# A change to a kernel

A Trainium2 kernel in raw Bass. Each change is traced through the code before it is run; then its result is given, and at the end why.

## The inputs

From the reference program:

~~~python
D_MODEL = 1024
BATCH = 1
SEQ = 512
DEPTH = 2
N_A = DEPTH // 2
N_B = DEPTH - N_A
GLA_HEADS = 4
GLA_QK = D_MODEL // 2
GLA_V = D_MODEL
GLA_HEAD_K = GLA_QK // GLA_HEADS
GLA_HEAD_V = GLA_V // GLA_HEADS
GATE_RANK = 16
GATE_TAU = 16.0
GLA_CHUNK = 64
GLA_IN = 2 * GLA_QK + 2 * GLA_V + GATE_RANK
SB_HEADS = 16
SB_HEAD_DIM = D_MODEL // SB_HEADS
BLOCK_Q = 128
D_FF = 4 * D_MODEL
DEEPNORM_ALPHA = (2.0 * DEPTH) ** 0.25
DEEPNORM_BETA = (8.0 * DEPTH) ** -0.25
LN_EPS = 1e-5
RMS_EPS = 1e-6
DEPTH_2 = 1
EPS = 1e-6
D_FF_2 = 4 * D_MODEL
M_HEADS = 4
M_DV = D_MODEL // 8
M_DQK = M_DV // 2
M_CONV = 5
M_CHUNK = 128
A_HEADS = 4
A_NOPE = D_MODEL // 8
A_ROPE = D_MODEL // 16
A_DV = D_MODEL // 8
A_DH = A_NOPE + A_ROPE
Q_LORA = D_MODEL // 4
KV_LORA = D_MODEL // 8
ROPE_THETA = 10000.0
Q_BLOCK = 128
M_QK_W = M_HEADS * M_DQK
M_V_W = M_HEADS * M_DV
N_GATES = 4 * M_HEADS
D_MIX = M_HEADS * M_DV + A_HEADS * A_DV
_drawn_inputs = setup_inputs
def setup_inputs(seed=0):
    out = dict(first_inputs(seed))
    for name, value in second_inputs(seed + 1).items():
        if name != "x":
            out[name + "_2"] = value
    return out
def setup_inputs(seed=0):
    import zlib
    import numpy as np
    out = dict(_drawn_inputs(seed))
    spreads = {}
    factors = {'gla_b_a': 5.54,
     'gla_norm_g': 8.0,
     'g_mix_norm_2': 4.28,
     'conv_b_2': 48.615,
     'g_mlstm_out_2': 37.822,
     'g_cq_2': 8.0,
     'g_ckv_2': 8.0,
     'g_q_2': 8.0,
     'g_k_2': 8.0,
     'g_ffn_norm_2': 9.321}
    for name, (base, spread) in spreads.items():
        noise = np.random.default_rng([zlib.crc32(name.encode()), seed]).standard_normal(out[name].shape)
        drawn = base * np.exp(spread * noise) if base else spread * noise
        out[name] = __import__('jax').numpy.asarray(drawn.astype(out[name].dtype))
    for name, factor in factors.items():
        out[name] = (out[name] * factor).astype(out[name].dtype)
    return out
~~~

## The kernel

This version passes the check below. Parts that the changes do not touch are left out, as marked.

~~~python
from contextlib import ExitStack
import numpy as np
import concourse.bass as bass
from concourse import mybir
F32 = mybir.dt.float32
F32R = mybir.dt.float32r
ALU = mybir.AluOpType
ACT = mybir.ActivationFunctionType
AX = mybir.AxisListType
P = 128
D = 1024
T = 512
C = D // P
TT = T // P
FFQ = 4
ALPHA = 4.0 ** 0.25
LN_EPS, RMS_EPS = 1e-5, 1e-6
GH = 4
GC = 64
SH = 16
MH = 4
AH = 4
RAW = 4
TWO_PI = 2 * np.pi
NEG = -1.0e30
ROUND = 12582912.0
_rest = TWO_PI - 6.28125
_mid = float(np.float16(_rest))
TWO_PI_PARTS = (6.28125, _mid, float(np.float32(_rest - _mid)))
MLP_BLOCKS = 2 * FFQ * C
B_GLA = 0
B_GLA_OUT = B_GLA + 25
B_MLP1 = B_GLA_OUT + C
B_SB = B_MLP1 + MLP_BLOCKS
B_SB_OUT = B_SB + 3 * C
B_MLP2 = B_SB_OUT + C
B_MIX = B_MLP2 + MLP_BLOCKS
B_MIX_OUT = B_MIX + 17
B_MLP3 = B_MIX_OUT + C
NB = B_MLP3 + MLP_BLOCKS
# ... lines 41 to 49 left out
NPAR = _n
NPAR1 = _cols["mixer's"][0]
TRI = [0, 512, 1024, 896]
class Steps:
    def __init__(self, semaphore, noted):
        self.semaphore, self.noted, self.count, self.seen = semaphore, noted, 0, set()
    def did(self, instruction, *name):
        instruction.then_inc(self.semaphore, 1)
        self.count += 1
        if name:
            assert name not in self.seen, name
            self.seen.add(name)
            self.noted[name] = self.count
    def __getitem__(self, name):
        name = name if isinstance(name, tuple) else (name,)
        if name not in self.noted and FINAL:
            raise KeyError(name)
        return self.noted.get(name, 1)
FINAL = []
def build(nc, counts, W, X, PAR, POS, Y, STOP=99):
    with ExitStack() as ctx:
        scopes = [ctx]
        def sb(name, shape, dt=F32):
            return scopes[-1].enter_context(nc.sbuf_tensor(name, shape, dt))
        def sem(name):
            return ctx.enter_context(nc.semaphore(name))
# ... lines 76 to 81 left out
        xh = sb("xh", [P, C, T], F32R)
        xl = sb("xl", [P, C, T], F32R)
# ... lines 84 to 161 left out
        banks = ctx.enter_context(nc.psum_tensor("banks", [P, 8, 512], F32))
        gb = [banks[:, k, :] for k in range(2)]
        def pc(name, a=0, b=None, rows=P):
            o, w = _cols[name]
            tile, o = (par, o) if o < NPAR1 else (par2, o - NPAR1)
            return tile[0:rows, o + a:o + (w if b is None else b)]
# ... lines 168 to 177 left out
        bank_free = [sem(f"bank_free{k}") for k in range(2)]
# ... lines 179 to 182 left out
        pe_step = sem("pe_step")
        act_step = sem("act_step")
        dve_step = sem("dve_step")
        PE = Steps(pe_step, counts[0])
        AS = Steps(act_step, counts[1])
        VS = Steps(dve_step, counts[2])
        NBX = B_SB if STOP == 1 else B_MIX if STOP == 2 else NB
        block = ctx.enter_context(nc.Block())
        def evacuated(eng, b):
            eng.wait_ge(bank_free[b % 2], b // 2 + 1)
        @block.sync
        def _(sp):
# ... lines 195 to 212 left out
        def _(pool):
            nc.gpsimd.memset(zero[:, :], 0.0).then_inc(zero_set, 1)
            pool.wait_ge(zero_set, 1)
            def split(b, r, k, first=False):
                pool.wait_ge(loaded[r], (b // RAW + 1) * 16 if isinstance(b, int) else (b - r) * (16 // RAW) + 16)
                if not first:
                    pool.wait_ge(block_done, b - 1)
                nc.gpsimd.tensor_tensor(
                    whi[k][:, :].rearrange("p (a b) -> p a b", b=T), raw[:, r, :].rearrange("p (a b) -> p a b", b=T),
                    zero[:, :].unsqueeze(1).broadcast_to([P, D // T, T]), ALU.add).then_inc(w_hi_done, 1)
                pool.wait_ge(w_hi_done, b + 1)
                nc.gpsimd.tensor_tensor(wlo[k][:, :], raw[:, r, :], whi[k][:, :].bitcast(F32),
                                        ALU.subtract).then_inc(w_ready, 1)
# ... lines 226 to 234 left out
        def _(pe):
            def product(b, k, free, hi, lo, chunk_ready=None, out=None):
                out = gb[k] if out is None else out
                pe.wait_ge(w_ready, b + 1)
                if free is not None:
                    pe.wait_ge(bank_free[k], free)
                for c in range(C):
                    if chunk_ready:
                        pe.wait_ge(dve_step, chunk_ready[c])
                    w = slice(c * P, c * P + P)
                    pe.matmul(out, whi[k][:, w], hi[:, c, :], start=(c == 0), stop=False)
                    pe.matmul(out, wlo[k][:, w], hi[:, c, :], start=False, stop=False)
                    m = pe.matmul(out, whi[k][:, w], lo[:, c, :], start=False, stop=(c == C - 1))
                m.then_inc(block_done, 1)
            def products(b0, n, hi=xh, lo=xl, chunk_ready=None):
                if n % 2:
                    product(b0, b0 % 2, b0 // 2 if b0 >= 2 else None, hi, lo, chunk_ready)
                    b0, n = b0 + 1, n - 1
                if b0 < 2:
                    for b in range(b0, b0 + 2):
                        product(b, b % 2, b // 2 if b >= 2 else None, hi, lo, chunk_ready)
                    b0, n = b0 + 2, n - 2
                with pe.Fori(0, n // 2) as i:
                    for j in range(2):
                        product(i * 2 + (b0 + j), (b0 + j) % 2, i + (b0 + j) // 2, hi, lo, chunk_ready)
            def mlp(b0, u0, chunk_ready):
                for q in range(FFQ):
                    products(b0, C, xh, xl, chunk_ready)
                    b0 += C
                    if q:
                        pe.wait_ge(hidden_ready, u0 + C * q)
                        products(b0, C, hh[(q - 1) % 2], hl[(q - 1) % 2])
                        b0 += C
                pe.wait_ge(hidden_ready, u0 + C * FFQ)
                products(b0, C, hh[(FFQ - 1) % 2], hl[(FFQ - 1) % 2])
            def norm_sums(name, parts):
                for k, part in enumerate(parts):
                    pe.wait_ge(dve_step, VS[name, "part", k])
                    PE.did(pe.matmul(banks[:, 2 + k, :], pc("ones"), part[:, :], start=True, stop=True),
                           name, "sum", k)
            def program(pe):
                products(B_GLA, 25, chunk_ready=[VS["x split", c] for c in range(C)])
                for t in range(TT):
                    for half in range(2):
                        n = 2 * t + half
                        evacuated(pe, B_GLA + 15)
                        evacuated(pe, B_GLA + 16)
                        if n >= 2:
                            pe.wait_ge(act_step, AS["v turned", n - 2])
                        for c in range(4):
                            m = pe.transpose(banks[:, 2 + n % 2, c * P:c * P + P],
                                             g_vT[:, 4 * half + c, t * P:t * P + P], pc("ident"))
                        PE.did(m, "v turned", n)
                for h in range(GH):
                    evacuated(pe, B_GLA)
                    pe.wait_ge(act_step, AS["v turned", 7])
                    if h:
                        pe.wait_ge(act_step, AS["z", h - 1])
# ... lines 293 to 295 left out
                    def turn_o(n):
                        pe.wait_ge(dve_step, VS["o normed", n])
                        if h and n == 4 * h:
                            pe.wait_ge(dve_step, VS["o gated", h - 1, 1])
                        for e in range(2):
                            m = pe.transpose(banks[:, e, (n % 4) * P:(n % 4) * P + P],
                                             g_on[:, n % 2, e * P:e * P + P], pc("ident"))
                        PE.did(m, "o turned", n)
                    for t in range(TT):
                        n = 4 * h + t
                        ts = slice(t * P, t * P + P)
                        pe.wait_ge(dve_step, VS["k end", h])
                        if n >= 1:
                            pe.wait_ge(dve_step, VS["att masked", n - 1])
                            pe.wait_ge(act_step, AS["k turned", n - 1])
                        PE.did(pe.matmul(banks[:, 3, 0:P], g_kd[:, ts], g_qd[:, ts], start=True, stop=True),
                               "att", n)
                        PE.did(pe.transpose(banks[:, 4, 0:P], g_ke[:, ts], pc("ident")), "k turned", n)
                        pe.wait_ge(act_step, AS["k turned", n])
                        if t == 0:
                            pe.wait_ge(act_step, AS["z", h])
# ... lines 317 to 319 left out
                        m = pe.matmul(banks[:, 7, 0:256], g_ket[0:64, n % 2, :], vs[0:64], start=True, stop=True)
                        if t < 3:
                            m = pe.matmul(banks[:, 2, 0:256], g_ket[64:P, n % 2, :], vs[64:P], start=True, stop=True)
                        PE.did(m, "u", n)
                        pe.wait_ge(dve_step, VS["att masked", n])
                        if n >= 2:
                            pe.wait_ge(dve_step, VS["o normed", n - 2])
                        o = banks[:, 5 + n % 2, 0:256]
                        PE.did(pe.matmul(o, g_att[:, n % 2, :], vs, start=True, stop=True, skip_group_check=True))
                        for k in range(2):
                            c = 2 * t + k
                            if c:
                                pe.wait_ge(dve_step, VS["S", h, c])
                                r = slice(64 * k, 64 * k + 64)
                                PE.did(pe.matmul(o[r], g_qd[:, t * P + 64 * k:t * P + 64 * k + 64], g_S[:, c % 2, :],
                                                 start=False, stop=True, skip_group_check=True), "inter", h, c)
                        if t:
                            turn_o(n - 1)
                    turn_o(4 * h + 3)
                pe.wait_ge(dve_step, VS["o gated", GH - 1, 1])
                products(B_GLA_OUT, C, chunk_ready=[VS["mix1 split", c] for c in range(C)])
                norm_sums("ln1", (s1, s2))
                mlp(B_MLP1, 0, [VS["ln1 split", c] for c in range(C)])
                norm_sums("ln2", (s1, s2))
                if STOP > 1:
                    Z = banks[:, 2:5, :].rearrange("p a b -> p (a b)")
                    R = banks[:, 5:8, :].rearrange("p a b -> p (a b)")
                    def project(c, parts):
                        for part in parts:
                            b = B_SB + 3 * c + part
                            pe.wait_ge(bank_free[(b - 1) % 2], (b - 1) // 2 + 1)
                            if part == 0 and c:
                                pe.wait_ge(act_step, AS["sv turned", c - 1])
                            product(b, b % 2, None, xh, xl,
                                    [VS["ln2 split", k] for k in range(C)] if c == 0 else None, gb[0])
                            if part == 2:
                                evacuated(pe, b)
                                for t in range(TT):
                                    m = pe.transpose(gb[0][:, t * P:t * P + P], t_vT[:, c % 2, t * P:t * P + P],
                                                     pc("ident"))
                                PE.did(m, "sv turned", c)
                    def scores(h):
                        r, c = slice(64 * (h % 2), 64 * (h % 2) + 64), h // 2
                        evacuated(pe, B_SB + 3 * c)
                        evacuated(pe, B_SB + 3 * c + 1)
                        if h:
                            pe.wait_ge(dve_step, VS["sb z", h - 1])
                        for i in range(TT):
                            m = pe.matmul(Z[:, TRI[i]:TRI[i] + T - i * P], t_k[r, c % 2, i * P:i * P + P],
                                          t_q[r, c % 2, i * P:T], start=True, stop=True, skip_group_check=True)
                        PE.did(m, "sb z", h)
                    def sums(h):
                        pe.wait_ge(dve_step, VS["sb sp", h])
                        for i in range(TT):
                            for j in range(i, TT):
                                for part, tile in enumerate((t_sh, t_sl)):
                                    m = pe.matmul(R[:, TRI[i] + (j - i) * P:TRI[i] + T - i * P],
                                                  t_one[:, 1 if j == i else 0, :],
                                                  tile[:, TRI[j]:TRI[j] + T - j * P],
                                                  start=(j == i and part == 0), stop=(j == TT - 1 and part == 1),
                                                  skip_group_check=True)
                        PE.did(m, "sb R", h)
                    def outputs(h):
                        r0, c = 64 * (h % 2), h // 2
                        pe.wait_ge(act_step, AS["sb w", h])
                        if h >= 2:
                            pe.wait_ge(dve_step, VS["sb split", c - 1])
                        for i in range(TT):
                            m = pe.matmul(gb[1][r0:r0 + 64, i * P:T], t_v[:, c % 2, i * P + r0:i * P + r0 + 64],
                                          t_e[:, h % 2, TRI[i]:TRI[i] + T - i * P], start=(i == 0), stop=(i == 3),
                                          skip_group_check=True)
                        PE.did(m, "sb o", h)
                    project(0, (0, 1, 2))
                    scores(0)
                    for h in range(SH):
                        c = h // 2 + 1
                        if c < C:
                            project(c, (2,) if h % 2 else (0, 1))
                        if h + 1 < SH:
                            scores(h + 1)
                        sums(h)
                        if h:
                            outputs(h - 1)
                    outputs(SH - 1)
                    pe.wait_ge(dve_step, VS["sb split", C - 1])
                    products(B_SB_OUT, C, t_oh, t_ol)
                    norm_sums("ln3", (s1, s2))
                    mlp(B_MLP2, 32, [VS["ln3 split", c] for c in range(C)])
                    norm_sums("ln4", (s1, s2))
                if STOP > 2:
                    norm_sums("rms1", (s2,))
                    products(B_MIX, 17, chunk_ready=[VS["rms1 split", c] for c in range(C)])
                    mixer_pe(pe)
                    products(B_MIX_OUT, C, chunk_ready=[VS["mix split", c] for c in range(C)])
                    norm_sums("rms2", (s2,))
                    mlp(B_MLP3, 64, [VS["rms2 split", c] for c in range(C)])
            def mixer_pe(pe):
                pe.wait_ge(par2_in, 16)
                evacuated(pe, B_MIX + 6)
                evacuated(pe, B_MIX + 7)
                for t in range(TT):
                    if t >= 2:
                        pe.wait_ge(act_step, AS["mv turned", t - 2])
                    for h in range(MH):
                        m = pe.transpose(banks[:, 2 + t % 2, h * P:h * P + P], m_vT[:, h, t * P:t * P + P], pc("ident"))
                    PE.did(m, "mv turned", t)
                pe.wait_ge(act_step, AS["mv turned", 3])
                for k, (name, tile) in enumerate((("ml G", m_I), ("ml e", m_u))):
                    pe.wait_ge(*((dve_step, VS["ml G"]) if k == 0 else (act_step, AS["ml e"])))
                    for t in range(TT):
                        m = pe.transpose(banks[:, 2 + k, t * 64:t * 64 + 64], tile[:, t * P:t * P + P],
                                         pc("ident", 0, 64, rows=64))
                    PE.did(m, name)
                pe.wait_ge(dve_step, VS["ml cols"])
                pe.wait_ge(dve_step, VS["ml qk", 3])
                Z = banks[:, 2:5, :].rearrange("p a b -> p (a b)")
                for h in range(MH):
# ... lines 437 to 460 left out
                    for t in range(TT):
                        pe.wait_ge(dve_step, VS["ml hn", h])
                        m = pe.transpose(banks[:, 0, t * P:t * P + P], m_hn[:, t, :], pc("ident"))
                    PE.did(m, "ml hT", h)
                pe.wait_ge(dve_step, VS["la sq"])
# ... lines 466 to 499 left out
                    def turn_p(t):
                        n = 4 * h + t
                        pe.wait_ge(dve_step, VS["la p", n])
                        if n >= 2:
                            pe.wait_ge(act_step, AS["la pT", n - 2])
                        for i in range(TT):
                            m = pe.transpose(banks[:, n % 2, i * P:i * P + P], a_p[:, n % 2, i * P:i * P + P],
                                             pc("ident"))
                        PE.did(m, "la pT", n)
# ... lines 509 to 528 left out
        def _(act):
            def last():
                act.wait_ge(act_step, AS.count)
            def bank(b):
                act.wait_ge(block_done, b + 1)
                return gb[b % 2]
            def mlp(b0, u0):
                for q in range(FFQ):
                    b = b0 + (2 * q - 1 if q else 0) * C
                    u = u0 + C * q
                    with act.Fori(0, C // 2) as i:
                        for j in range(2):
                            act.wait_ge(up_squared, i * 2 + (u + j + 1))
                            act.wait_ge(block_done, i * 2 + (b + j + 1))
                            nc.scalar.activation(relu[:, j, :], gb[(b + j) % 2], ACT.Relu).then_inc(relu_done, 1)
            def squares(name, b0=None, normed=None):
                for c in range(C):
                    if b0 is None:
                        act.wait_ge(act_step, AS[normed, "out", c])
                    else:
                        evacuated(act, b0 + c)
                    if c >= 2:
                        act.wait_ge(dve_step, VS[name, "sq added", c - 2])
                    AS.did(nc.scalar.activation(sq[:, c % 2, :], res[:, c, :], ACT.Square), name, "sq", c)
            def norm(name, g, b, eps, center, split):
                act.wait_ge(dve_step, VS[name, "var"])
                AS.did(nc.scalar.activation(rstd[:, :], tmp2[:, 0, :], ACT.Ln, bias=pc(eps)))
                last()
                AS.did(nc.scalar.activation(rstd[:, :], rstd[:, :], ACT.Exp, scale=-0.5), name, "rstd")
                for c in range(C):
                    act.wait_ge(dve_step, VS[name, "scaled", c])
                    if center:
                        AS.did(nc.scalar.activation(res[:, c, :], tmp[:, c % 2, :], ACT.Identity,
                                                    scale=pc(g[0], g[1] + c, g[1] + c + 1),
                                                    bias=pc(b[0], b[1] + c, b[1] + c + 1)), name, "out", c)
                        if split:
                            last()
                            AS.did(nc.scalar.activation(xh[:, c, :], res[:, c, :], ACT.Copy), name, "hi", c)
                    else:
                        AS.did(nc.scalar.activation(tmp2[:, c % 2, :], tmp[:, c % 2, :], ACT.Copy,
                                                    scale=pc(g[0], g[1] + c, g[1] + c + 1)), name, "out", c)
                        last()
                        AS.did(nc.scalar.activation(xh[:, c, :], tmp2[:, c % 2, :], ACT.Copy), name, "hi", c)
            def mixer_act(act):
                act.dma_start(par2[:, :], PAR[:, NPAR1:NPAR]).then_inc(par2_in, 16)
                for t in range(TT):
                    act.wait_ge(pe_step, PE["mv turned", t])
                    AS.did(nc.scalar.activation(m_v[:, t, :, 0:P], banks[:, 2 + t % 2, :].rearrange(
                        "p (h n) -> p h n", n=P), ACT.Copy), "mv turned", t)
# ... lines 578 to 593 left out
                for h in range(MH):
                    for d in range(2):
# ... lines 596 to 598 left out
                        for i in range(TT):
                            G = m_Gc[:, i, 32 * d + h:32 * d + h + 1]
# ... lines 601 to 643 left out
                for h in range(AH):
                    for side in range(2):
# ... lines 646 to 655 left out
                        last()
                        AS.did(nc.scalar.activation(rstd[:, :], rstd[:, :], ACT.Exp, scale=-0.5), "la nrstd", h, side)
                    for t in range(TT):
                        n = 4 * h + t
# ... lines 660 to 662 left out
                        AS.did(nc.scalar.activation(a_p[:, n % 2, :], banks[:, 6 + n % 2, :], ACT.Exp,
                                                    scale=192 ** -0.5, bias=m_dn[:, n % 2:n % 2 + 1],
                                                    accum_out=m_ss[:, n % 2:n % 2 + 1]), "la e", n)
                        last()
                        AS.did(nc.scalar.activation(m_ss[:, 3:4], m_ss[:, n % 2:n % 2 + 1], ACT.Copy), "la l", n)
                        act.wait_ge(pe_step, PE["la pT", n])
                        if h and t == 0:
                            act.wait_ge(pe_step, PE["la out", h - 1])
                        AS.did(nc.scalar.activation(a_pT[:, :, t * P:t * P + P], banks[:, n % 2, :].rearrange(
                            "p (i t) -> p i t", t=P), ACT.Copy), "la pT", n)
            act.wait_ge(par_in, 16)
            for c in range(C):
                act.wait_ge(x_in[c], 16)
                AS.did(nc.scalar.activation(xh[:, c, :], res[:, c, :], ACT.Copy), "x hi", c)
            b = bank(0)
            nc.scalar.activation(g_a1[:, :], b[0:16, :], ACT.Copy).then_inc(bank_free[0], 1)
            for c in range(C):
                evacuated(act, B_GLA + 17 + c)
                if c >= 2:
                    act.wait_ge(dve_step, VS["g silu", c - 2])
                AS.did(nc.scalar.activation(tmp[:, c % 2, :], g_g[:, c, :], ACT.Sigmoid), "g sig", c)
            for n in range(8):
                act.wait_ge(pe_step, PE["v turned", n])
                AS.did(nc.scalar.activation(g_v[:, n // 2, (n % 2) * 512:(n % 2) * 512 + 512], banks[:, 2 + n % 2, :],
                                            ACT.Copy), "v turned", n)
            for h in range(GH):
                act.wait_ge(pe_step, PE["gate", h])
# ... lines 690 to 692 left out
                last()
                AS.did(nc.scalar.activation(g_e[:, :], g_ab[:, :], ACT.Exp, scale=-1.0))
                last()
                AS.did(nc.scalar.activation(g_e[:, :], g_e[:, :], ACT.Ln, bias=pc("one", 0, 1)), "l", h)
                act.wait_ge(dve_step, VS["to end", h])
                bl = g_b[:, :].rearrange("p (n c) -> p n c", c=GC)[:, :, GC - 1]
                AS.did(nc.scalar.activation(tmp[:, 0, :], g_b[:, :], ACT.Exp, scale=1 / 16.0), "eb", h)
                AS.did(nc.scalar.activation(tmp[:, 1, :], g_b[:, :], ACT.Exp, scale=-1 / 16.0), "enb", h)
                AS.did(nc.scalar.activation(tmp2[:, 1, :], tmp2[:, 0, :], ACT.Exp, scale=1 / 16.0), "ee", h)
                if h:
                    act.wait_ge(dve_step, VS["S", h - 1, 7])
                AS.did(nc.scalar.activation(g_dec[:, :], bl, ACT.Exp, scale=1 / 16.0), "dec", h)
                for t in range(TT):
                    n = 4 * h + t
                    act.wait_ge(pe_step, PE["k turned", n])
                    AS.did(nc.scalar.activation(g_ket[:, n % 2, :], banks[:, 4, 0:P], ACT.Copy),
                           "k turned", n)
                    act.wait_ge(pe_step, PE["inter", h, 2 * t + 1])
                    o = banks[:, 5 + n % 2, 0:256]
                    if n >= 2:
                        act.wait_ge(dve_step, VS["o normed", n - 2])
                    AS.did(nc.scalar.activation(g_junk[:, :], o, ACT.Square, accum_out=g_ss[:, 2 * (n % 2):2 * (n % 2) + 1]))
                    last()
                    s = g_ss[:, 2 * (n % 2):2 * (n % 2) + 1]
                    d = g_ss[:, 2 * (n % 2) + 1:2 * (n % 2) + 2]
                    AS.did(nc.scalar.activation(d, s, ACT.Ln, scale=1 / 256.0, bias=pc("rms_eps")))
                    last()
                    AS.did(nc.scalar.activation(d, d, ACT.Exp, scale=-0.5), "o rstd", n)
            squares("ln1", B_GLA_OUT)
            norm("ln1", ("ln", 0), ("ln", 8), "ln_eps", True, True)
            mlp(B_MLP1, 0)
            squares("ln2", B_MLP1 + 7 * C)
            norm("ln2", ("ln", 16), ("ln", 24), "ln_eps", True, STOP > 1)
            if STOP > 1:
                AS.did(nc.scalar.activation(t_one[:, 0, :], pc("one"), ACT.Copy))
                AS.did(nc.scalar.activation(t_one[:, 1, :], pc("tri"), ACT.Copy), "ones split")
                def v_turned(c):
                    act.wait_ge(pe_step, PE["sv turned", c])
                    if c >= 2:
                        act.wait_ge(pe_step, PE["sb o", 2 * c - 3])
                    AS.did(nc.scalar.activation(t_v[:, c % 2, :], gb[0], ACT.Copy), "sv turned", c)
                def softplus(h):
                    e = t_e[:, h % 2, :]
                    act.wait_ge(dve_step, VS["sb m", h])
                    AS.did(nc.scalar.activation(e, e, ACT.Exp))
                    last()
                    AS.did(nc.scalar.activation(e, e, ACT.Ln, bias=pc("one", 0, 1)), "sb l", h)
                v_turned(0)
                softplus(0)
                for h in range(SH):
                    if h + 1 < SH:
                        softplus(h + 1)
                    if h % 2 and h // 2 + 1 < C:
                        v_turned(h // 2 + 1)
                    act.wait_ge(dve_step, VS["sb lw", h])
                    AS.did(nc.scalar.activation(t_e[:, h % 2, :], t_sp[:, h % 2, :], ACT.Exp), "sb w", h)
                squares("ln3", B_SB_OUT)
                norm("ln3", ("ln", 32), ("ln", 40), "ln_eps", True, True)
                mlp(B_MLP2, 32)
                squares("ln4", B_MLP2 + 7 * C)
                norm("ln4", ("ln", 48), ("ln", 56), "ln_eps", True, False)
            if STOP > 2:
                squares("rms1", normed="ln4")
                norm("rms1", ("gmix", 0), None, "rms_eps", False, True)
                mixer_act(act)
                squares("rms2", B_MIX_OUT)
                norm("rms2", ("gffn", 0), None, "rms_eps", False, True)
                mlp(B_MLP3, 64)
        @block.vector
        def _(dve):
            def last():
                dve.wait_ge(dve_step, VS.count)
            def take(dst, b, scale=1.0, bank=None):
                dve.wait_ge(block_done, b + 1)
                nc.vector.tensor_scalar(dst, gb[b % 2] if bank is None else bank, scale, None, ALU.mult).then_inc(bank_free[b % 2], 1)
            def add_residual(name, b0, alpha, sums):
                for c in range(C):
                    b = b0 + c
                    dve.wait_ge(block_done, b + 1)
                    nc.vector.scalar_tensor_tensor(out=res[:, c, :], in0=res[:, c, :], scalar=alpha, in1=gb[b % 2],
                                                   op0=ALU.mult, op1=ALU.add).then_inc(bank_free[b % 2], 1)
                    evacuated(dve, b)
                    if sums:
                        add_sums(name, c, sums)
            def add_sums(name, c, sums):
                if sums == 2:
                    if c == 0:
                        VS.did(nc.vector.tensor_copy(s1[:, :], res[:, c, :]))
                    else:
                        last()
                        VS.did(nc.vector.tensor_tensor(s1[:, :], s1[:, :], res[:, c, :], ALU.add),
                               *((name, "part", 0) if c == C - 1 else ()))
                dve.wait_ge(act_step, AS[name, "sq", c])
                if c == 0:
# ... lines 787 to 790 left out
                if c == C - 1:
                    last()
                    VS.did(nc.vector.tensor_copy(sq[0:1, 0, 0:2], s2[0:1, 0:2]), name, "part", 1 if sums == 2 else 0)
            def norm(name, center, split):
                if center:
                    dve.wait_ge(pe_step, PE[name, "sum", 0])
                    VS.did(nc.vector.tensor_copy(mean[:, :], banks[:, 2, :]))
                    last()
                    VS.did(nc.vector.tensor_tensor(tmp2[:, 1, :], mean[:, :], mean[:, :], ALU.mult))
                    last()
                    dve.wait_ge(pe_step, PE[name, "sum", 1])
                    VS.did(nc.vector.tensor_tensor(tmp2[:, 0, :], banks[:, 3, :], tmp2[:, 1, :], ALU.subtract))
                    last()
                    VS.did(nc.vector.tensor_scalar(tmp2[:, 0, :], tmp2[:, 0, :], 0.0, None, ALU.max), name, "var")
                else:
                    dve.wait_ge(pe_step, PE[name, "sum", 0])
                    VS.did(nc.vector.tensor_copy(tmp2[:, 0, :], banks[:, 2, :]), name, "var")
                def low(c):
                    dve.wait_ge(act_step, AS[name, "hi", c])
                    src = res[:, c, :] if center else tmp2[:, c % 2, :]
                    VS.did(nc.vector.tensor_tensor(xl[:, c, :], src, xh[:, c, :].bitcast(F32), ALU.subtract),
                           name + " split", c)
                dve.wait_ge(act_step, AS[name, "rstd"])
                for c in range(C):
                    if c >= 2:
                        dve.wait_ge(act_step, AS[name, "out", c - 2])
                    if center:
                        VS.did(nc.vector.tensor_tensor(tmp[:, c % 2, :], res[:, c, :], mean[:, :], ALU.subtract))
                        last()
                        VS.did(nc.vector.tensor_tensor(tmp[:, c % 2, :], tmp[:, c % 2, :], rstd[:, :], ALU.mult),
                               name, "scaled", c)
                    else:
                        VS.did(nc.vector.tensor_tensor(tmp[:, c % 2, :], res[:, c, :], rstd[:, :], ALU.mult),
                               name, "scaled", c)
                    if split and c:
                        low(c - 1)
                if split:
                    low(C - 1)
            def split_pair(c):
                dve.wait_ge(pe_step, PE["sb o", 2 * c + 1])
                VS.did(nc.vector.tensor_copy(t_oh[:, c, :], gb[1]))
                last()
                VS.did(nc.vector.tensor_tensor(t_ol[:, c, :], gb[1], t_oh[:, c, :].bitcast(F32), ALU.subtract),
                       "sb split", c)
            def mlp(b0, u0, alpha, name, sums):
                def down(b, first):
                    with dve.Fori(0, C // 2) as i:
                        for j in range(2):
                            dve.wait_ge(block_done, i * 2 + (b + j + 1))
                            r = res[:, bass.ds(i * 2 + j, 1), :].rearrange("p a t -> p (a t)")
                            nc.vector.scalar_tensor_tensor(
                                out=r, in0=r, scalar=alpha if first else 1.0, in1=gb[(b + j) % 2],
                                op0=ALU.mult, op1=ALU.add).then_inc(bank_free[(b + j) % 2], 1)
                for q in range(FFQ):
                    b = b0 + (2 * q - 1 if q else 0) * C
                    u = u0 + C * q
                    with dve.Fori(0, C // 2) as i:
                        for j in range(2):
                            dve.wait_ge(relu_done, i * 2 + (u + j + 1))
                            nc.vector.scalar_tensor_tensor(out=tmp2[:, j, :], in0=gb[(b + j) % 2], scalar=0.0,
                                                           in1=relu[:, j, :], op0=ALU.max,
                                                           op1=ALU.mult).then_inc(bank_free[(b + j) % 2], 1)
                            dve.wait_ge(bank_free[(b + j) % 2], i + ((b + j) // 2 + 1))
                            h = hh[q % 2][:, bass.ds(i * 2 + j, 1), :].rearrange("p a t -> p (a t)")
                            l = hl[q % 2][:, bass.ds(i * 2 + j, 1), :].rearrange("p a t -> p (a t)")
                            nc.vector.tensor_scalar(h, tmp2[:, j, :], 1.0, None, ALU.mult).then_inc(up_squared, 1)
                            dve.wait_ge(up_squared, i * 2 + (u + j + 3))
                            nc.vector.tensor_tensor(l, tmp2[:, j, :], h.bitcast(F32),
                                                    ALU.subtract).then_inc(hidden_ready, 1)
                    if q:
                        down(b + C, q == 1)
                add_residual(name, b0 + 7 * C, 1.0, sums)
            def split_out(c, src):
                last()
                VS.did(nc.vector.tensor_scalar(xh[:, c, :], src, 1.0, None, ALU.mult))
                last()
                VS.did(nc.vector.tensor_tensor(xl[:, c, :], src, xh[:, c, :].bitcast(F32), ALU.subtract),
                       "mix split", c)
            def mixer_dve(dve):
# ... lines 870 to 880 left out
                nc.vector.tensor_copy(m_kpe[:, :], banks[0:64, (B_MIX + 15) % 2, :])\
                    .then_inc(bank_free[(B_MIX + 15) % 2], 1)
                k = (B_MIX + 16) % 2
                dve.wait_ge(block_done, B_MIX + 17)
                VS.did(nc.vector.tensor_copy(m_F[:, :], banks[0:64, k, :]))
                nc.vector.tensor_copy(m_I[:, :], banks[64:P, k, :]).then_inc(bank_free[k], 1)
                last()
                VS.did(nc.vector.tensor_scalar(m_F[:, :], m_F[:, :], pc("bf", rows=64), None, ALU.add), "ml F")
# ... lines 889 to 928 left out
                Z = banks[:, 2:5, :].rearrange("p a b -> p (a b)")[:, 0:1280]
# ... lines 930 to 1030 left out
            for c in range(C):
                dve.wait_ge(act_step, AS["x hi", c])
                VS.did(nc.vector.tensor_tensor(xl[:, c, :], res[:, c, :], xh[:, c, :].bitcast(F32), ALU.subtract),
                       "x split", c)
            for c in range(8):
                take(g_qk[:, c, :], B_GLA + 1 + c)
            for c in range(C):
                take(g_vT[:, c, :], B_GLA + 9 + c)
            for c in range(C):
                take(g_g[:, c, :], B_GLA + 17 + c)
                if c:
                    dve.wait_ge(act_step, AS["g sig", c - 1])
# ... lines 1043 to 1047 left out
            for h in range(GH):
# ... lines 1049 to 1065 left out
                for t in range(TT):
# ... lines 1067 to 1088 left out
                                                                  scalar=g_dec[:, c:c + 1], in1=u, op0=ALU.mult,
                                                                  op1=ALU.add), "S", h, c + 1)
                    VS.noted[("state", n)] = VS.count
                    dve.wait_ge(act_step, AS["o rstd", n])
                    if n >= 2:
                        dve.wait_ge(pe_step, PE["o turned", n - 2])
                    VS.did(nc.vector.tensor_scalar(g_on[:, n % 2, :], banks[:, 5 + n % 2, 0:256],
                                                   g_ss[:, 2 * (n % 2) + 1:2 * (n % 2) + 2], None, ALU.mult),
                           "o normed", n)
                dve.wait_ge(pe_step, PE["o turned", 4 * h + 3])
                for e in range(2):
                    c = 2 * h + e
                    VS.did(nc.vector.scalar_tensor_tensor(out=tmp2[:, e, :], in0=banks[:, e, :],
                                                          scalar=pc("normg", e, e + 1), in1=g_g[:, c, :],
                                                          op0=ALU.mult, op1=ALU.mult), "o gated", h, e)
                    last()
                    VS.did(nc.vector.tensor_scalar(xh[:, c, :], tmp2[:, e, :], 1.0, None, ALU.mult))
                    last()
                    VS.did(nc.vector.tensor_tensor(xl[:, c, :], tmp2[:, e, :], xh[:, c, :].bitcast(F32),
                                                   ALU.subtract), "mix1 split", c)
            add_residual("ln1", B_GLA_OUT, ALPHA, 2)
            norm("ln1", True, True)
            mlp(B_MLP1, 0, ALPHA, "ln2", 2)
            norm("ln2", True, STOP > 1)
            if STOP > 1:
                Z = banks[:, 2:5, :].rearrange("p a b -> p (a b)")[:, 0:1280]
                R = banks[:, 5:8, :].rearrange("p a b -> p (a b)")[:, 0:1280]
                def take_pair(c, parts):
                    for part in parts:
                        if c >= 2:
                            dve.wait_ge(pe_step, PE["sb o" if part == 2 else "sb z", 2 * c - 3])
                        take((t_q, t_k, t_vT)[part][:, c % 2, :], B_SB + 3 * c + part, 0.125 if part == 0 else 1.0,
                             gb[0])
                def take_scores(h):
                    dve.wait_ge(pe_step, PE["sb z", h])
                    VS.did(nc.vector.tensor_copy(t_z[:, h % 2, :], Z), "sb z", h)
                    last()
                    if h >= 2:
                        dve.wait_ge(pe_step, PE["sb o", h - 2])
                    VS.did(nc.vector.tensor_scalar(t_e[:, h % 2, :], t_z[:, h % 2, :], 40.0, None, ALU.min),
                           "sb m", h)
                def diagonal(tile, mask, op):
                    d = tile.rearrange("p (a b) -> p a b", b=256)[:, 0:5:2, 0:P]
                    VS.did(nc.vector.tensor_tensor(d, d, pc(mask).unsqueeze(1).broadcast_to([P, 3, P]), op))
                    return nc.vector.tensor_tensor(tile[:, 896:1024], tile[:, 896:1024], pc(mask), op)
                def softplus(h):
                    sp = t_sp[:, h % 2, :]
                    dve.wait_ge(act_step, AS["sb l", h])
                    VS.did(nc.vector.tensor_tensor(sp, t_z[:, h % 2, :], t_e[:, h % 2, :], ALU.max))
                    last()
                    VS.did(diagonal(sp, "strict", ALU.mult))
                    last()
                    VS.did(nc.vector.tensor_scalar(t_sh[:, :], sp, 1.0, None, ALU.mult))
                    last()
                    VS.did(nc.vector.tensor_tensor(t_sl[:, :], sp, t_sh[:, :].bitcast(F32), ALU.subtract),
                           "sb sp", h)
                take_pair(0, (0, 1, 2))
                take_scores(0)
                dve.wait_ge(act_step, AS["ones split"])
                for h in range(SH):
                    softplus(h)
                    c = h // 2 + 1
                    if c < C:
                        take_pair(c, (2,) if h % 2 else (0, 1))
                    if h + 1 < SH:
                        take_scores(h + 1)
                    sp = t_sp[:, h % 2, :]
                    dve.wait_ge(pe_step, PE["sb R", h])
                    VS.did(nc.vector.tensor_tensor(sp, t_z[:, h % 2, :], R, ALU.subtract))
                    last()
                    VS.did(diagonal(sp, "neg_sb", ALU.add), "sb lw", h)
                    if h % 2 == 0 and h:
                        split_pair(h // 2 - 1)
                split_pair(C - 1)
                add_residual("ln3", B_SB_OUT, ALPHA, 2)
                norm("ln3", True, True)
                mlp(B_MLP2, 32, ALPHA, "ln4", 2)
                norm("ln4", True, False)
            if STOP > 2:
                for c in range(C):
                    dve.wait_ge(act_step, AS["ln4", "out", c])
                    add_sums("rms1", c, 1)
                norm("rms1", False, True)
                mixer_dve(dve)
                add_residual("rms2", B_MIX_OUT, 1.0, 1)
                norm("rms2", False, True)
                mlp(B_MLP3, 64, 1.0, "last", 0)
            for c in range(C if STOP > 2 else 0):
                VS.did(nc.vector.tensor_copy(tmp2[0:1, 0, c:c + 1], res[0:1, c, 0:1]), "out", c)
            if STOP == 1:
                for c in range(C):
                    dve.wait_ge(act_step, AS["ln2", "out", c])
                    VS.did(nc.vector.tensor_copy(tmp2[0:1, 0, c:c + 1], res[0:1, c, 0:1]), "out", c)
            if STOP == 2:
# ... lines 1183 to 1185 left out
def blocks(w):
    w = np.asarray(w)
    n = w.shape[1] // P
    return w.reshape(C, P, n, P).transpose(2, 1, 0, 3).reshape(n, P, D)
def placed(w, at):
    w = np.asarray(w)
    out = np.zeros((D, P), w.dtype)
    out[:, at] = w
    return blocks(out)
def mlp_stream(up, down):
    up, down = blocks(up), [blocks(np.asarray(down)[q * D:q * D + D]) for q in range(FFQ)]
    parts = [up[0:C]]
    for q in range(1, FFQ):
        parts += [up[q * C:q * C + C], down[q - 1]]
    return np.concatenate(parts + [down[FFQ - 1]])
def chunked(v, rows=P):
    return np.asarray(v).reshape(-1, rows).T
def _dram(**inp):
# ... lines 1204 to 1214 left out
    W = np.ascontiguousarray(np.concatenate(stream))
    par = np.zeros((P, NPAR), np.float32)
    def put(name, a, row=0):
        o, w = _cols[name]
        a = np.asarray(a)
        par[row:row + a.shape[0], o:o + a.shape[1]] = a
# ... lines 1221 to 1270 left out
STOP_AT = 99
def kernel(**inputs):
# ... lines 1273 to 1277 left out
    for second in range(2):
# ... lines 1279 to 1281 left out
        aps = [nc.dram_tensor(n, a.shape, mybir.dt.from_np(a.dtype), kind="ExternalInput").ap()
               for n, a in (("w_stream", W), ("x_t", x), ("params", par), ("pos", pos))]
        y = nc.dram_tensor("y_t", (C, P, T), F32, kind="ExternalOutput").ap()
# ... lines 1285 to 1288 left out
~~~

## The check

Each version is built for the chip and then run in the instruction-level simulator with its race detector on. The run must end, and the outputs must be finite and agree with the reference within bounds. A version can fail by a data race, a semaphore race, a deadlock, NaN or inf, wrong values, a read of memory that it has not written, or a refusal by the build. The simulator fills memory that was never written with NaN and refuses most reads of bytes that still belong to an earlier tile.

## Change 1, to the kernel above

~~~diff
--- before.py
+++ after.py
@@ -344,20 +344,18 @@
                 if STOP > 1:
                     Z = banks[:, 2:5, :].rearrange("p a b -> p (a b)")
                     R = banks[:, 5:8, :].rearrange("p a b -> p (a b)")
-                    def project(c, parts):
-                        for part in parts:
-                            b = B_SB + 3 * c + part
-                            pe.wait_ge(bank_free[(b - 1) % 2], (b - 1) // 2 + 1)
-                            if part == 0 and c:
-                                pe.wait_ge(act_step, AS["sv turned", c - 1])
-                            product(b, b % 2, None, xh, xl,
-                                    [VS["ln2 split", k] for k in range(C)] if c == 0 else None, gb[0])
-                            if part == 2:
-                                evacuated(pe, b)
-                                for t in range(TT):
-                                    m = pe.transpose(gb[0][:, t * P:t * P + P], t_vT[:, c % 2, t * P:t * P + P],
-                                                     pc("ident"))
-                                PE.did(m, "sv turned", c)
+                    def project(c, part):
+                        b = B_SB + 3 * c + part
+                        evacuated(pe, b - 1)
+                        if part == 0 and c:
+                            pe.wait_ge(act_step, AS["sv turned", c - 1])
+                        product(b, b % 2, None, xh, xl,
+                                [VS["ln2 split", k] for k in range(C)] if c == 0 else None, gb[0])
+                    def turn_v(c):
+                        evacuated(pe, B_SB + 3 * c + 2)
+                        for t in range(TT):
+                            m = pe.transpose(gb[0][:, t * P:t * P + P], t_vT[:, c % 2, t * P:t * P + P], pc("ident"))
+                        PE.did(m, "sv turned", c)
                     def scores(h):
                         r, c = slice(64 * (h % 2), 64 * (h % 2) + 64), h // 2
                         evacuated(pe, B_SB + 3 * c)
@@ -389,15 +387,22 @@
                                           t_e[:, h % 2, TRI[i]:TRI[i] + T - i * P], start=(i == 0), stop=(i == 3),
                                           skip_group_check=True)
                         PE.did(m, "sb o", h)
-                    project(0, (0, 1, 2))
+                    for part in range(3):
+                        project(0, part)
+                    turn_v(0)
                     scores(0)
                     for h in range(SH):
                         c = h // 2 + 1
-                        if c < C:
-                            project(c, (2,) if h % 2 else (0, 1))
                         if h + 1 < SH:
                             scores(h + 1)
+                        if c < C:
+                            project(c, 2 if h % 2 else 0)
                         sums(h)
+                        if c < C:
+                            if h % 2:
+                                turn_v(c)
+                            else:
+                                project(c, 1)
                         if h:
                             outputs(h - 1)
                     outputs(SH - 1)
@@ -737,15 +742,30 @@
                     AS.did(nc.scalar.activation(e, e, ACT.Exp))
                     last()
                     AS.did(nc.scalar.activation(e, e, ACT.Ln, bias=pc("one", 0, 1)), "sb l", h)
+                def take_pair(c, part):
+                    b = B_SB + 3 * c + part
+                    if c >= 2:
+                        act.wait_ge(pe_step, PE[("sv turned", c - 2) if part == 2 else ("sb z", 2 * c - 3)])
+                    bank(b)
+                    nc.scalar.activation((t_q, t_k, t_vT)[part][:, c % 2, :], gb[0], ACT.Copy,
+                                         scale=0.125 if part == 0 else 1.0).then_inc(bank_free[b % 2], 1)
+                for part in range(3):
+                    take_pair(0, part)
                 v_turned(0)
                 softplus(0)
                 for h in range(SH):
+                    c = h // 2 + 1
                     if h + 1 < SH:
                         softplus(h + 1)
-                    if h % 2 and h // 2 + 1 < C:
-                        v_turned(h // 2 + 1)
+                    if c < C:
+                        take_pair(c, 2 if h % 2 else 0)
                     act.wait_ge(dve_step, VS["sb lw", h])
                     AS.did(nc.scalar.activation(t_e[:, h % 2, :], t_sp[:, h % 2, :], ACT.Exp), "sb w", h)
+                    if c < C:
+                        if h % 2:
+                            v_turned(c)
+                        else:
+                            take_pair(c, 1)
                 squares("ln3", B_SB_OUT)
                 norm("ln3", ("ln", 32), ("ln", 40), "ln_eps", True, True)
                 mlp(B_MLP2, 32)
@@ -1113,12 +1133,6 @@
             if STOP > 1:
                 Z = banks[:, 2:5, :].rearrange("p a b -> p (a b)")[:, 0:1280]
                 R = banks[:, 5:8, :].rearrange("p a b -> p (a b)")[:, 0:1280]
-                def take_pair(c, parts):
-                    for part in parts:
-                        if c >= 2:
-                            dve.wait_ge(pe_step, PE["sb o" if part == 2 else "sb z", 2 * c - 3])
-                        take((t_q, t_k, t_vT)[part][:, c % 2, :], B_SB + 3 * c + part, 0.125 if part == 0 else 1.0,
-                             gb[0])
                 def take_scores(h):
                     dve.wait_ge(pe_step, PE["sb z", h])
                     VS.did(nc.vector.tensor_copy(t_z[:, h % 2, :], Z), "sb z", h)
@@ -1134,24 +1148,25 @@
                 def softplus(h):
                     sp = t_sp[:, h % 2, :]
                     dve.wait_ge(act_step, AS["sb l", h])
+                    if h >= 2:
+                        dve.wait_ge(act_step, AS["sb w", h - 2])
                     VS.did(nc.vector.tensor_tensor(sp, t_z[:, h % 2, :], t_e[:, h % 2, :], ALU.max))
                     last()
                     VS.did(diagonal(sp, "strict", ALU.mult))
                     last()
+                    if h:
+                        dve.wait_ge(pe_step, PE["sb R", h - 1])
                     VS.did(nc.vector.tensor_scalar(t_sh[:, :], sp, 1.0, None, ALU.mult))
                     last()
                     VS.did(nc.vector.tensor_tensor(t_sl[:, :], sp, t_sh[:, :].bitcast(F32), ALU.subtract),
                            "sb sp", h)
-                take_pair(0, (0, 1, 2))
                 take_scores(0)
                 dve.wait_ge(act_step, AS["ones split"])
+                softplus(0)
                 for h in range(SH):
-                    softplus(h)
-                    c = h // 2 + 1
-                    if c < C:
-                        take_pair(c, (2,) if h % 2 else (0, 1))
                     if h + 1 < SH:
                         take_scores(h + 1)
+                        softplus(h + 1)
                     sp = t_sp[:, h % 2, :]
                     dve.wait_ge(pe_step, PE["sb R", h])
                     VS.did(nc.vector.tensor_tensor(sp, t_z[:, h % 2, :], R, ALU.subtract))
~~~

### Trace

1. The hunks in order.
   - PE helpers: `project(c, part)` handles one block b = B_SB + 3c + part into `gb[0]` (bank 0). `turn_v(c)` takes over the transposes of `t_vT` into bank 0.
   - PE loop: `scores(h + 1)` moves ahead of the projection. `sums(h)` comes next, then `turn_v(c)` for odd h or `project(c, 1)` for even h, then `outputs(h - 1)`.
   - ACT: a new `take_pair(c, part)` copies `gb[0]` to `t_q`/`t_k`/`t_vT` and increments `bank_free[b % 2]`. In the loop, `softplus(h + 1)` precedes the take. `v_turned(c)` or `take_pair(c, 1)` follows "sb w" h.
   - DVE: `take_pair` is removed, along with its `block_done` waits and its waits on "sb o"/"sb z" 2c-3.
   - DVE `softplus` gains waits on "sb w" h-2 and "sb R" h-1. The loop now runs `softplus(h + 1)` before the read of R (banks 5 to 7) for h.

2. Numbers: B_GLA_OUT = 25, B_MLP1 = 33, B_SB = 33 + 64 = 97, B_SB_OUT = 121. `project(0, 0)` is b = 97, and `evacuated(pe, 96)` waits for `bank_free[0]` ≥ 49. This is the same threshold as the old `(b - 1) // 2 + 1`. Block 96 was evacuated by DVE in `add_residual`, so bank 0 is free.

3. Can `bank_free` receive unordered increments now that ACT replaces DVE for blocks 97 to 120? DVE increments for 96, PE waits for that before b = 97, and ACT waits for `block_done` ≥ 98 through `bank(b)`. Every later project waits for b-1, so the increments form a chain. At b = 121, PE waits for `bank_free[1]` ≥ 60, which is block 119 from ACT, before DVE can increment for 121. The semaphore has one ordered history.

4. Operands: ACT reads fp32 PSUM and writes SBUF with an immediate scale. The Trainium skill's PSUM page lets ScalarE read PSUM. Slot reuse: `t_q`/`t_k` slot c % 2 is last read by scores(2c-3), and the new wait names "sb z" 2c-3. `t_vT` slot c % 2 is last read by turn_v(c-2), and the wait names "sv turned" c-2 on PE. Both match their last readers.

5. Could scores(0) overwrite banks 2 and 3 while DVE reads the ln2 sums, since DVE no longer evacuates block 97? product(97) waits for "ln2 split" 0 to 7, and those steps are later on DVE than the reads of banks 2 and 3. ACT's evacuation follows that product, so scores(0) is ordered after the reads.

6. First trips. PE issues project 97, 98, 99, turn_v(0), scores(0). ACT takes 97, 98, 99, then runs v_turned(0) and softplus(0). DVE runs take_scores(0) and softplus(0). At h = 0 PE runs scores(1), project(1,0) = 100, sums(0), project(1,1) = 101.
   - project(1,0) needs "sv turned" 0 on ACT, which is done.
   - ACT at h = 0: softplus(1) needs "sb m" 1. DVE take_scores(1) has h = 1, so it carries no "sb o" wait. ACT then takes 100.
   - PE runs sums(0) after "sb sp" 0, then project 101 after block 100 is evacuated.
   - DVE runs softplus(1) once "sb R" 0 is reached, then subtracts R and issues "sb lw" 0. ACT issues "sb w" 0 and takes 101.
   Trip 0 completes.

7. Trip h = 1, c = 1. PE order: scores(2), project(1,2) = block 102, sums(1), turn_v(1), outputs(0).
   - scores(2) needs 100 and 101 evacuated and "sb z" 1; all are met.
   - project(1,2) needs 101 evacuated; it runs.
   - sums(1) needs "sb sp" 1; it is met.
   - turn_v(1) begins with `evacuated(pe, B_SB + 3 * c + 2)`, that is `bank_free[0]` ≥ 52 for block 102.

8. Who makes that increment? Only ACT `take_pair(1, 2)`. In ACT's loop at h = 1 the order is `softplus(h + 1)` = softplus(2), then `take_pair(c, 2 if h % 2 else 0)`. softplus(2) begins with `act.wait_ge(dve_step, VS["sb m", 2])`.

9. Who makes "sb m" 2? DVE `take_scores(2)` in its trip h = 1. It copies Z, then meets `if h >= 2: dve.wait_ge(pe_step, PE["sb o", h - 2])`, which is "sb o" 0. That step is `outputs(0)`, which PE issues at h = 1 after `turn_v(1)`.

10. The loop is therefore: PE turn_v(1) waits for ACT take of 102; ACT is at softplus(2), waiting for DVE "sb m" 2; DVE waits for PE "sb o" 0; PE reaches that only after turn_v(1). Can any wait be met another way? `pe_step` rises only through `PE.did` on PE, and "sb o" 0 is counted after "sv turned" 1. `dve_step` rises only on DVE, which is blocked. `bank_free[0]` reads 51 after block 100 and needs 52. No other printed engine increments it for block 102. The cycle holds on every schedule. In the old order DVE took block 102 before take_scores(2), so PE reached outputs(0).

11. A middle trip shows the same shape. At h = 2, project(2,1) waits for take(2,0). ACT puts that take after softplus(3), softplus(3) needs "sb m" 3, that needs "sb o" 1, and `outputs(1)` follows project(2,1).

12. Is R safe, now that "sb sp" h+1 precedes the DVE read of R for h? sums(1) follows project(1,2), which needs 101 evacuated. ACT takes 101 after "sb w" 0, hence after "sb lw" 0. sums(2) follows project(2,0), which needs "sv turned" 1 on ACT, after "sb w" 1. At h = 14, c = 8 and there is no project. sums(14) waits only for "sb sp" 14, which precedes DVE's read of R for 13. The preceding scores(15), turn_v(7) and outputs(12) do not require "sb lw" 13. The PSUM page says a TensorE write and a VectorE read of one bank and quadrant at once is a collision. This is a second fault, but it lies at trip 14, beyond the point where the run has stopped.

13. Are there races before the stop? `t_sp` slot reuse is covered by "sb w" h-2. `t_sh`/`t_sl` reuse is covered by "sb R" h-1. `t_e` is covered by "sb o" h-2. Bank 0 is handed over by `bank_free`, and before project(c, 0) by "sv turned" c-1 as well. v_turned(1) would read bank 0 only after turn_v(1). Up to trip 1 every handover printed is ordered. The allocations of the `t_` buffers are left out, and nothing is rested on them.

14. Weighing: the three-engine cycle at h = 1 is certain and is met first. The missing order on banks 5 to 7 at h = 14 and 15 is real but not reached. The forecast is a deadlock, with PE at turn_v(1), ACT at softplus(2) and DVE in take_scores(2).

Verdict before the run: it deadlocks (chance of passing: 2 in 100).

### Result

The version deadlocked.

~~~text
DeadlockException: Deadlock detected!
simulate(): machine quiescent with 41 timeline(s) still parked — deadlock:
  core 0 I-1718: parked on SemWait { wait: SyncWait { sync_type: semaphore, id: 120, ant_name: Some("bank_free0"), wait_mode: sem_ge_imm, wait_value: Some(52), wait_reg: None }, receive_overhead_ns: 29 }
  core 0 I-171: parked on SemWait { wait: SyncWait { sync_type: semaphore, id: 119, ant_name: Some("block_done"), wait_mode: sem_ge_reg, wait_value: None, wait_reg: Some("Pool_Pool___fori_151_i_snap_154") }, receive_overhead_ns: 35 }
  core 0 I-5156: parked on SemWait { wait: SyncWait { sync_type: semaphore, id: 128, ant_name: Some("dve_step"), wait_mode: sem_ge_imm, wait_value: Some(234), wait_reg: None }, receive_overhead_ns: 8 }
[cut]
~~~

## Trying a fix

Steps 7 to 10 found it. `bank_free0` at 52 is `turn_v(1)` waiting for block 102's take, which sits behind ACT's `softplus(2)`. The 234 on `dve_step` is likely "sb m" 2; the cut message names no engine for it. Step 12's missing order on R is mended too.

~~~diff
--- before.py
+++ after.py
@@ -369,4 +369,6 @@
                     def sums(h):
                         pe.wait_ge(dve_step, VS["sb sp", h])
+                        if h:
+                            pe.wait_ge(dve_step, VS["sb lw", h - 1])
                         for i in range(TT):
                             for j in range(i, TT):
@@ -756,8 +758,8 @@
                 for h in range(SH):
                     c = h // 2 + 1
+                    if c < C:
+                        take_pair(c, 2 if h % 2 else 0)
                     if h + 1 < SH:
                         softplus(h + 1)
-                    if c < C:
-                        take_pair(c, 2 if h % 2 else 0)
                     act.wait_ge(dve_step, VS["sb lw", h])
                     AS.did(nc.scalar.activation(t_e[:, h % 2, :], t_sp[:, h % 2, :], ACT.Exp), "sb w", h)
~~~

ACT's first take now needs only work that PE issues before `sums(h)`, so `turn_v(c)` or `project(c, 1)` can proceed, `outputs(h - 1)` follows and "sb m" h+1 becomes reachable. The wait on "sb lw" h-1 keeps `sums(h)` off R until DVE has read it; DVE reaches that step in trip h-1 and needs only "sb R" h-1, so no new cycle appears. Left-out buffer allocations are the remaining risk, and it looks small. Chance of passing: 88 in 100.

The patched version passed the check.

The patched version passed, though not run on a chip. Its ACT reordering cures the ring but gives up the lead of `softplus(h + 1)` over the first take. The new wait is redundant for `sums(1)` to `sums(13)`; no run tested it alone. Moving DVE's `softplus(h + 1)` behind the subtract could order R instead. "needs only "sb R" h-1" is false: DVE first meets "sb z" h, "sb l" h and, from h = 2, "sb o" h-2 and "sb w" h-2.

## Why change 1 failed

The deciding rule comes from the code: each engine's printed program meets its waits in order, and no other printed instruction supplies these counts. Before the change, DVE took the projected block before its own wait on "sb o". A chip would hang too (not run), since the ring is in the kernel's own semaphores. For R, a producer's "ready" step does not show that the previous result in the same banks has been read; DVE's old order supplied that.

The trace in hindsight. The forecast was right, and steps 7 to 10 decided it. Step 12's second fault was never met by a run: the deadlock came first, and the patched version passed with its wait already in place. By the code it is real for `sums(14)`, and `sums(15)` has the same gap, since "sb sp" 15 precedes DVE's read of R for 14. The wait on "sb lw" h-1 closes both.

To carry over. When an evacuation moves to another engine, write down each engine's new order of waits up to the trips in which each guard first becomes active (here h = 1 decides, where `take_scores(2)` first waits for "sb o"), and look for a ring among the waits of all the engines. Then check the last trips, where work that supplied an order by accident has ended.
